# Reordering the first projection phase on the scalar and GPSIMD engines, and moving the gate-row stores from the sync queue to the GPSIMD queue

A Trainium2 kernel in raw Bass, reviewed for correctness before it was run.

## The reference

~~~python
import math
import jax, jax.numpy as jnp
from jax import lax
import numpy as np
D_MODEL = 2048
BATCH = 1
SEQ = 512
DEPTH = 1
HEAD_DIM = 128
D_MIX = D_MODEL
D_CONV = D_MIX // 4
D_FOX = (3 * D_MIX) // 8
D_NSA = D_MIX - D_CONV - D_FOX
H_FOX = D_FOX // HEAD_DIM
H_NSA = D_NSA // HEAD_DIM
NSA_KV_HEADS = 2
NSA_GROUP = H_NSA // NSA_KV_HEADS
NSA_KV_DIM = NSA_KV_HEADS * HEAD_DIM
CONV_WIDTH = 3
Q_BLOCK = 128
CMP_LEN = 32
CMP_STRIDE = 16
CMP_HIDDEN = 256
SEL_LEN = 64
SEL_TOPK = 16
WINDOW = 512
REL_BUCKETS = 32
REL_MAX_DIST = 128
NORM_EPS = 1e-6
NEG_BIG = -1e30
FORCED_SCORE = 1e4
N_IN = 4 * D_CONV + 4 * D_FOX + H_FOX + 2 * D_NSA + 6 * NSA_KV_DIM + 3 * H_NSA
kernel_name = "hybrid_conv_fox_nsa_trunk"
def _split_sizes():
    return ([D_CONV] * 4
            + [D_FOX] * 3 + [H_FOX, D_FOX]
            + [D_NSA] + [NSA_KV_DIM] * 6
            + [3 * H_NSA, D_NSA])
def _split_columns(proj):
    pts, acc = [], 0
    for w in _split_sizes()[:-1]:
        acc += w
        pts.append(acc)
    return jnp.split(proj, pts, axis=-1)
def _rms_norm(x, g):
    xf = x.astype(jnp.float32)
    y = xf * lax.rsqrt(jnp.mean(xf * xf, axis=-1, keepdims=True) + NORM_EPS)
    return (y * g.astype(jnp.float32)).astype(x.dtype)
def _t5_bucket(dist):
    max_exact = REL_BUCKETS // 2
    n = jnp.maximum(dist, 0)
    nf = jnp.maximum(n, max_exact).astype(jnp.float32)
    large = max_exact + (jnp.log(nf / max_exact) / math.log(REL_MAX_DIST / max_exact)
                         * (REL_BUCKETS - max_exact)).astype(jnp.int32)
    return jnp.where(n < max_exact, n, jnp.minimum(large, REL_BUCKETS - 1))
def _short_conv(u, gate_b, gate_c, conv_w):
    y = gate_c * u
    s = y.shape[1]
    yp = jnp.pad(y, ((0, 0), (CONV_WIDTH - 1, 0), (0, 0)))
    z = sum(conv_w[j] * yp[:, j:j + s] for j in range(CONV_WIDTH))
    return gate_b * z
def _forgetting_attention(q, k, v, f_logit, b_f):
    b, s, h, _ = q.shape
    scale = HEAD_DIM ** -0.5
    log_f = jax.nn.log_sigmoid(f_logit.astype(jnp.float32) + b_f.astype(jnp.float32))
    cum = lax.cumsum(log_f, axis=1).swapaxes(1, 2)
    nb = s // Q_BLOCK
    qb = q.reshape(b, nb, Q_BLOCK, h, HEAD_DIM).swapaxes(0, 1)
    cq = cum.reshape(b, h, nb, Q_BLOCK).transpose(2, 0, 1, 3)
    kpos = jnp.arange(s)
    def block(args):
        i, qi, ci = args
        qpos = i * Q_BLOCK + jnp.arange(Q_BLOCK)
        sc = jnp.einsum('bqhd,bkhd->bhqk', qi, k, preferred_element_type=jnp.float32) * scale
        sc = sc + ci[..., :, None] - cum[:, :, None, :]
        sc = jnp.where(kpos[None, :] <= qpos[:, None], sc, -jnp.inf)
        p = jax.nn.softmax(sc, axis=-1)
        return jnp.einsum('bhqk,bkhd->bqhd', p.astype(v.dtype), v)
    out = lax.map(block, (jnp.arange(nb), qb, cq))
    return out.swapaxes(0, 1).reshape(b, s, h * HEAD_DIM)
def _compress(kv, pe, w1, w2, blk_idx):
    b, _, g, _ = kv.shape
    n = blk_idx.shape[0]
    blocks = kv[:, blk_idx] + pe[:, None, :]
    flat = blocks.transpose(0, 1, 3, 2, 4).reshape(b, n, g, CMP_LEN * HEAD_DIM)
    return jax.nn.silu(flat @ w1) @ w2
def _native_sparse_attention(q, kc, vc, ks, vs, kw, vw, g_logit,
                             pe_k, w1_k, w2_k, pe_v, w1_v, w2_v, rel_bias):
    b, s = q.shape[:2]
    g_, r_ = NSA_KV_HEADS, NSA_GROUP
    scale = HEAD_DIM ** -0.5
    q = q.reshape(b, s, g_, r_, HEAD_DIM)
    kc, vc, ks, vs, kw, vw = [t.reshape(b, s, g_, HEAD_DIM) for t in (kc, vc, ks, vs, kw, vw)]
    n_cmp = (s - CMP_LEN) // CMP_STRIDE + 1
    blk_idx = np.arange(n_cmp)[:, None] * CMP_STRIDE + np.arange(CMP_LEN)[None, :]
    cmp_end = jnp.asarray(blk_idx[:, -1], dtype=jnp.int32)
    k_cmp = _compress(kc, pe_k, w1_k, w2_k, blk_idx)
    v_cmp = _compress(vc, pe_v, w1_v, w2_v, blk_idx)
    n_sel = s // SEL_LEN
    k_top = min(SEL_TOPK, n_sel)
    sel_start = np.arange(n_sel) * SEL_LEN
    c_lo = np.arange(n_cmp)[:, None] * CMP_STRIDE
    overlap = (c_lo < sel_start[None, :] + SEL_LEN) & (c_lo + CMP_LEN > sel_start[None, :])
    cmp_to_sel = jnp.asarray(overlap, dtype=jnp.float32)
    ks_blk = ks.reshape(b, n_sel, SEL_LEN, g_, HEAD_DIM).transpose(0, 3, 1, 2, 4)
    vs_blk = vs.reshape(b, n_sel, SEL_LEN, g_, HEAD_DIM).transpose(0, 3, 1, 2, 4)
    kw_pad = jnp.pad(kw, ((0, 0), (WINDOW, 0), (0, 0), (0, 0)))
    vw_pad = jnp.pad(vw, ((0, 0), (WINDOW, 0), (0, 0), (0, 0)))
    bias_tab = rel_bias.reshape(REL_BUCKETS, g_, r_).transpose(1, 2, 0)
    gates = jax.nn.sigmoid(g_logit.astype(jnp.float32)).reshape(b, s, g_, r_, 3)
    nb = s // Q_BLOCK
    qb = q.reshape(b, nb, Q_BLOCK, g_, r_, HEAD_DIM).swapaxes(0, 1)
    gb = gates.reshape(b, nb, Q_BLOCK, g_, r_, 3).swapaxes(0, 1)
    bidx = jnp.arange(b)[:, None, None, None]
    gidx = jnp.arange(g_)[None, :, None, None]
    g6 = jnp.arange(g_)[None, :, None, None, None, None]
    r6 = jnp.arange(r_)[None, None, :, None, None, None]
    sel_j = jnp.arange(n_sel)
    def block(args):
        i, qi, gi = args
        qpos = i * Q_BLOCK + jnp.arange(Q_BLOCK)
        s_c = jnp.einsum('bqgrd,bngd->bgrqn', qi, k_cmp, preferred_element_type=jnp.float32) * scale
        s_c = s_c + bias_tab[:, :, _t5_bucket(qpos[:, None] - cmp_end[None, :])]
        mask_c = cmp_end[None, :] <= qpos[:, None]
        p_c = jax.nn.softmax(jnp.where(mask_c, s_c, NEG_BIG), axis=-1)
        p_c = jnp.where(jnp.any(mask_c, axis=-1)[:, None], p_c, 0.0)
        o_c = jnp.einsum('bgrqn,bngd->bqgrd', p_c.astype(v_cmp.dtype), v_cmp)
        imp = jnp.einsum('bgrqn,nm->bgqm', p_c, cmp_to_sel)
        own = qpos // SEL_LEN
        eligible = sel_j[None, :] * SEL_LEN <= qpos[:, None]
        forced = ((sel_j[None, :] == 0) | (sel_j[None, :] == own[:, None])
                  | (sel_j[None, :] == own[:, None] - 1))
        score = jnp.where(eligible, jnp.where(forced, FORCED_SCORE, imp), -1.0)
        top_val, top_idx = lax.top_k(score, k_top)
        k_sel = ks_blk[bidx, gidx, top_idx]
        v_sel = vs_blk[bidx, gidx, top_idx]
        pos_sel = top_idx[..., None] * SEL_LEN + jnp.arange(SEL_LEN)
        dist_s = qpos[None, None, :, None, None] - pos_sel
        mask_s = (dist_s >= 0) & (top_val >= 0.0)[..., None]
        s_s = jnp.einsum('bqgrd,bgqkld->bgrqkl', qi, k_sel, preferred_element_type=jnp.float32) * scale
        s_s = s_s + bias_tab[g6, r6, _t5_bucket(dist_s)[:, :, None]]
        s_s = jnp.where(mask_s[:, :, None], s_s, NEG_BIG).reshape(b, g_, r_, Q_BLOCK, k_top * SEL_LEN)
        p_s = jax.nn.softmax(s_s, axis=-1).reshape(b, g_, r_, Q_BLOCK, k_top, SEL_LEN)
        o_s = jnp.einsum('bgrqkl,bgqkld->bqgrd', p_s.astype(v_sel.dtype), v_sel)
        k_win = lax.dynamic_slice_in_dim(kw_pad, i * Q_BLOCK, WINDOW + Q_BLOCK, axis=1)
        v_win = lax.dynamic_slice_in_dim(vw_pad, i * Q_BLOCK, WINDOW + Q_BLOCK, axis=1)
        kpos = i * Q_BLOCK - WINDOW + jnp.arange(WINDOW + Q_BLOCK)
        dist_w = qpos[:, None] - kpos[None, :]
        mask_w = (dist_w >= 0) & (dist_w < WINDOW) & (kpos[None, :] >= 0)
        s_w = jnp.einsum('bqgrd,bkgd->bgrqk', qi, k_win, preferred_element_type=jnp.float32) * scale
        s_w = s_w + bias_tab[:, :, _t5_bucket(dist_w)]
        p_w = jax.nn.softmax(jnp.where(mask_w, s_w, NEG_BIG), axis=-1)
        o_w = jnp.einsum('bgrqk,bkgd->bqgrd', p_w.astype(v_win.dtype), v_win)
        out = gi[..., 0:1] * o_c + gi[..., 1:2] * o_s + gi[..., 2:3] * o_w
        return out.astype(qi.dtype)
    out = lax.map(block, (jnp.arange(nb), qb, gb))
    return out.swapaxes(0, 1).reshape(b, s, H_NSA * HEAD_DIM)
def setup_inputs(seed: int = 0) -> dict:
    key = jax.random.key(seed)
    ks = jax.random.split(key, 18)
    f32 = jnp.float32
    def nrm(k, shape, sc):
        return jax.random.normal(k, shape, f32) * sc
    flat_cmp = CMP_LEN * HEAD_DIM
    return {
        'x': nrm(ks[0], (BATCH, SEQ, D_MODEL), 1.0),
        'c': nrm(ks[1], (BATCH, D_MODEL), 1.0),
        'w_ada': nrm(ks[2], (DEPTH, D_MODEL, 3 * D_MODEL), 0.5 * D_MODEL ** -0.5),
        'b_ada': nrm(ks[3], (DEPTH, 3 * D_MODEL), 0.02),
        'pre_norm': 1.0 + nrm(ks[4], (DEPTH, D_MODEL), 0.05),
        'post_norm': 1.0 + nrm(ks[5], (DEPTH, D_MODEL), 0.05),
        'w_in': nrm(ks[6], (DEPTH, D_MODEL, N_IN), D_MODEL ** -0.5),
        'b_forget': jax.random.uniform(ks[7], (DEPTH, H_FOX), f32, 1.0, 4.0),
        'conv_w': nrm(ks[8], (DEPTH, CONV_WIDTH, D_CONV), CONV_WIDTH ** -0.5),
        'cmp_pe_k': nrm(ks[9], (DEPTH, CMP_LEN, HEAD_DIM), 0.5),
        'cmp_w1_k': nrm(ks[10], (DEPTH, flat_cmp, CMP_HIDDEN), flat_cmp ** -0.5),
        'cmp_w2_k': nrm(ks[11], (DEPTH, CMP_HIDDEN, HEAD_DIM), 2.0 * CMP_HIDDEN ** -0.5),
        'cmp_pe_v': nrm(ks[12], (DEPTH, CMP_LEN, HEAD_DIM), 0.5),
        'cmp_w1_v': nrm(ks[13], (DEPTH, flat_cmp, CMP_HIDDEN), flat_cmp ** -0.5),
        'cmp_w2_v': nrm(ks[14], (DEPTH, CMP_HIDDEN, HEAD_DIM), 2.0 * CMP_HIDDEN ** -0.5),
        'w_out': nrm(ks[15], (DEPTH, D_MIX, D_MODEL), D_MIX ** -0.5),
        'rel_bias': nrm(ks[16], (REL_BUCKETS, H_NSA), 0.5),
    }
def reference(x, c, w_ada, b_ada, pre_norm, post_norm, w_in, b_forget, conv_w,
              cmp_pe_k, cmp_w1_k, cmp_w2_k, cmp_pe_v, cmp_w1_v, cmp_w2_v, w_out, rel_bias):
    b, s, _ = x.shape
    c_act = jax.nn.silu(c)
    for l in range(DEPTH):
        mod = c_act @ w_ada[l] + b_ada[l]
        shift, scale, gate = jnp.split(mod, 3, axis=-1)
        h = _rms_norm(x, pre_norm[l]) * (1.0 + scale[:, None]) + shift[:, None]
        proj = h @ w_in[l]
        (u_a, gb_a, gc_a, z_a,
         q_f, k_f, v_f, f_f, z_f,
         q_n, kc_n, vc_n, ks_n, vs_n, kw_n, vw_n, g_n, z_n) = _split_columns(proj)
        y_a = _short_conv(u_a, gb_a, gc_a, conv_w[l])
        y_f = _forgetting_attention(q_f.reshape(b, s, H_FOX, HEAD_DIM),
                                    k_f.reshape(b, s, H_FOX, HEAD_DIM),
                                    v_f.reshape(b, s, H_FOX, HEAD_DIM),
                                    f_f, b_forget[l])
        y_n = _native_sparse_attention(q_n, kc_n, vc_n, ks_n, vs_n, kw_n, vw_n, g_n,
                                       cmp_pe_k[l], cmp_w1_k[l], cmp_w2_k[l],
                                       cmp_pe_v[l], cmp_w1_v[l], cmp_w2_v[l], rel_bias)
        y = jnp.concatenate([y_a * jax.nn.silu(z_a),
                             y_f * jax.nn.silu(z_f),
                             y_n * jax.nn.silu(z_n)], axis=-1) @ w_out[l]
        x = x + gate[:, None] * _rms_norm(y, post_norm[l])
    return x
_drawn_inputs = setup_inputs
def setup_inputs(seed=0):
    import zlib
    import numpy as np
    out = dict(_drawn_inputs(seed))
    spreads = {}
    factors = {'post_norm': 3.658, 'cmp_pe_k': 3.112}
    for name, (base, spread) in spreads.items():
        noise = np.random.default_rng([zlib.crc32(name.encode()), seed]).standard_normal(out[name].shape)
        drawn = base * np.exp(spread * noise) if base else spread * noise
        out[name] = __import__('jax').numpy.asarray(drawn.astype(out[name].dtype))
    for name, factor in factors.items():
        out[name] = (out[name] * factor).astype(out[name].dtype)
    return out
~~~

## The kernel before

This version passed the check below.

Parts that the change does not touch are left out, as marked.

~~~python
from contextlib import ExitStack
import numpy as np
import concourse.bass as bass
from concourse import mybir
F32 = mybir.dt.float32
F32R = mybir.dt.float32r
ALU = mybir.AluOpType
ACT = mybir.ActivationFunctionType
AX = mybir.AxisListType
P = 128
D = 2048
S = 512
KT = D // P
ST = S // P
HD = 128
D_CONV = D // 4
D_FOX = 3 * D // 8
D_NSA = D - D_CONV - D_FOX
HF = D_FOX // HD
HN = D_NSA // HD
KVG = 2
CT = D_CONV // P
CW = 3
CMP_LEN, CMP_STRIDE, CMP_HID = 32, 16, 256
NC = (S - CMP_LEN) // CMP_STRIDE + 1
CPAD = 32
BUCKETS, MAX_DIST = 32, 128
EPS = 1e-6
NEG = -1e30
SCALE = HD ** -0.5
U_A = 0
GB_A, GC_A, Z_A = D_CONV, 2 * D_CONV, 3 * D_CONV
Q_F = 4 * D_CONV
K_F, V_F = Q_F + D_FOX, Q_F + 2 * D_FOX
F_F = Q_F + 3 * D_FOX
Z_F = F_F + HF
Q_N = Z_F + D_FOX
KV = KVG * HD
KC, VC, KS, VS, KW, VW = (Q_N + D_NSA + i * KV for i in range(6))
G_N = VW + KV
Z_N = G_N + 3 * HN
N_IN = Z_N + D_NSA
R_C, R_PRE, R_ADA, R_CONV, R_POST = 0, KT, 2 * KT, 5 * KT, 5 * KT + CW * CT
R_ALL = R_POST + KT
PANEL = [(V_F, 512, 0), (V_F + 512, D_FOX + HF - 512, 512), (VS, KV, D_FOX + HF),
         (VW, KV + 3 * HN, D_FOX + HF + KV)]
PW = sum(n for _, n, _ in PANEL)
PF, PVS, PVW, PG = D_FOX, D_FOX + HF, D_FOX + HF + KV, D_FOX + HF + 2 * KV
SLOT = 1120
NRAW, NSPLIT, NADA = 4, 4, 4
VEC = S + P
SW = [(b + 1) * P for b in range(ST)]
SO = [sum(SW[:b]) for b in range(ST)]
SALL = sum(SW)
TW = [S - k * P for k in range(ST)]
TO = [sum(TW[:k]) for k in range(ST)]
# ... lines 57 to 65 left out
TILES, JOBS = tiles_and_jobs()
NT = len(TILES)
CMP_TILES, CMP_PER = 4, 4
EARLY = 4
LATE = 8
Y_FIRST = 4
OUT_ORDER = [k for k in range(KT) if k != CT - 1] + [CT - 1]
# ... lines 73 to 102 left out
UNITS, N_FIRST, FIRST_AT, AT, HALF_AT, CMP_AT = weight_units()
NU = len(UNITS)
FIRST_LATE = NU - LATE
N_PANEL = AT[0] - N_FIRST
def layer_program(nc, x, c, w_ada, b_ada, pre_norm, post_norm, w_in, b_forget, conv_w,
                  pe_k, w1_k, w2_k, pe_v, w1_v, w2_v, w_out, rel_bias, consts, onehot, out):
    ctx = ExitStack()
    with ctx:
        top = [ctx.enter_context(nc.sbuf_tensor("arena", [P, 56960], F32))]
# ... lines 112 to 178 left out
        t5_dram = nc.dram_tensor("t5_rows", [HN, VEC], F32, kind="Internal").ap()
        gate_dram = nc.dram_tensor("gate_row", [1, D], F32, kind="Internal").ap()
        t5_wide = nc.dram_tensor("t5_wide", [HN, P, VEC], F32, kind="Internal").ap()
        bank = [ctx.enter_context(nc.psum_tensor(f"bank{i}", [P, S], F32)) for i in range(8)]
        ACC = [bank[2], bank[3]]
        SB = [bank[6], bank[6], bank[5], bank[4]]
        SBO = [CPAD, 2 * CPAD + SW[0], CPAD, 0]
        SC = [bank[6][:, 0:NC], bank[6][:, CPAD + SW[0]:CPAD + SW[0] + NC], bank[5][:, 0:NC],
              bank[6][:, 2 * CPAD + SW[0] + SW[1]:2 * CPAD + SW[0] + SW[1] + NC]]
        T0, T1, OB = bank[0], bank[1], bank[7]
        YB = [bank[i] for i in (1, 2, 7, 3, 4, 5, 6, 0)]
        def sem(name):
            return ctx.enter_context(nc.semaphore(name))
# ... lines 192 to 241 left out
        def y_of(kind, i):
            return {"za": i, "zf": CT + i, "zn": CT + HF + i}[kind]
        def partial(t):
            kind, i = TILES[t]
            return {"kw": kw[:, i % KVG, :], "u": u_sb[:, :], "gc": conv_y[:, CW - 1:]}[kind]
        def lo_of(u):
            return (first_lo, u + 1) if u < N_FIRST else (lo_done, u + 1 - N_FIRST)
        def split(u):
            n = UNITS[u][2]
            if u >= FIRST_LATE:
# ... lines 252 to 254 left out
        def _(sp):
# ... lines 256 to 278 left out
            def weight_unit(u):
                kind, where, n = UNITS[u]
                if u >= NRAW:
                    sp.wait_ge(*lo_of(u - NRAW))
                dst = w_raw[:, u % NRAW, 0:n]
                if kind == "first":
                    src = w_in[0, where[0] * P:(where[0] + 1) * P, KC:KC + 3 * KV]
                elif kind == "panel":
                    b, k, step = where
                    c0, w, _ = PANEL[b]
                    dst = dst.rearrange("p (k n) -> p k n", k=step)
                    src = w_in[0, k * P:(k + step) * P, c0:c0 + w].rearrange("(k p) n -> p k n", p=P)
                elif kind == "tile":
                    (name, i), half = TILES[where[0]], where[1]
                    c0, n_k = COL0[name] + i * P, KT // 2
                    dst = dst.rearrange("p (k n) -> p k n", k=n_k)
                    src = w_in[0, half * n_k * P:(half + 1) * n_k * P, c0:c0 + P].rearrange(
                        "(k p) n -> p k n", p=P)
                elif kind == "cmp":
                    w1, q = (w1_k, w1_v)[where[0] // 8], where[0] % 8
                    dst = dst.rearrange("p (k n) -> p k n", k=4)
                    src = w1[0, q * S:(q + 1) * S, :].rearrange("(k p) n -> p k n", p=P)
                else:
                    half, k = where
                    src = w_out[0, k * P:(k + 1) * P, half * D // 2:(half + 1) * D // 2]
                sp.dma_start(dst, src).then_inc(raw_in[u % NRAW], 16)
            for chunk in range(D // 256):
                for q in range(4):
                    ada_unit(4 * chunk + q)
                if chunk == 0:
                    sp.dma_start(oneh[:, :], onehot).then_inc(misc_in, 16)
                    sp.dma_start(rel[:, :], rel_bias).then_inc(misc_in, 16)
                    sp.dma_start(bf[:, :], b_forget.broadcast_to([P, HF])).then_inc(misc_in, 16)
                    sp.dma_start(w2[:, 0, :, :], w2_k[0].rearrange("(k p) n -> p k n", p=P)).then_inc(misc_in, 16)
                    sp.dma_start(w2[:, 1, :, :], w2_v[0].rearrange("(k p) n -> p k n", p=P)).then_inc(misc_in, 16)
                for u in range(FIRST_AT[2 * chunk], (FIRST_AT + [N_FIRST] * 2)[2 * chunk + 2]):
                    weight_unit(u)
            sp.wait_ge(vec_done, 1)
            sp.dma_start(t5_dram, vec[:, :]).then_inc(t5_out, 16)
            def gate_store(n):
                sp.wait_ge(mod_read, D // 256 + n + 1)
                sp.dma_start(gate_dram[:, n * S:(n + 1) * S], (pcT, sq_out)[n % 2][0:1, :]).then_inc(row_out[n % 2], 16)
            for i in range(N_PANEL):
                weight_unit(N_FIRST + i)
                if i < 16:
                    ada_unit(4 * (D // 256) + i)
                if i >= 10 and (i - 10) % 3 == 0 and (i - 10) // 3 < 4:
                    gate_store((i - 10) // 3)
                if i == 2:
                    sp.wait_ge(t5_out, 16)
                    sp.dma_start(t5_wide, bass.AP(tensor=t5_dram.tensor, offset=0,
                                                  ap=[[VEC, HN], [0, P], [1, VEC]])).then_inc(t5_out, 16)
            sp.wait_ge(t5_out, 32)
            for i in range(2):
                sp.wait_ge(row_out[i], 32)
            def bias_load(h):
                if h >= 2:
                    sp.wait_ge(nmx_done, 3 * (h - 2) + 2)
                    sp.wait_ge(bias_c_done, h - 1)
                src = bass.AP(tensor=t5_wide.tensor, offset=h * P * VEC + P - 1, ap=[[VEC - 1, P], [1, S]])
                sp.dma_start(bias_t[:, h % 2, :], src).then_inc(bias_in[h % 2], 16)
            bias_load(0)
            for t in range(NT):
                if (t + 2) % 7 == 0 and (t + 2) // 7 < HN:
                    bias_load((t + 2) // 7)
                for u in range(AT[t], AT[t + 1]):
                    weight_unit(u)
            for u in range(AT[NT], NU):
                weight_unit(u)
            sp.wait_ge(*lo_of(NU - 1))
            for s in range(2):
                sp.dma_start(x_again[:, s, :], x[0, s * P:(s + 1) * P, :]).then_inc(xa_in[s], 16)
            for s in range(ST):
                for half in range(2):
                    cs = slice(half * D // 2, (half + 1) * D // 2)
                    sp.wait_ge(fin_done, 2 * s + half + 1)
                    sp.dma_start(out[0, s * P:(s + 1) * P, cs], fin[:, s % 2, cs]).then_inc(stored[s % 2], 16)
                if s + 2 < ST:
                    sp.dma_start(x_again[:, s % 2, :], x[0, (s + 2) * P:(s + 3) * P, :]).then_inc(xa_in[s % 2], 16)
            for i in range(2):
                sp.wait_ge(stored[i], 32 * (ST // 2))
        @block.tensor
        def _(pe):
            def exact(dst, a_hi, a_lo, b_hi, b_lo, first, last):
                pe.matmul(dst, a_hi, b_hi, start=first, stop=False)
                pe.matmul(dst, a_hi, b_lo, start=False, stop=False)
                return pe.matmul(dst, a_lo, b_hi, start=False, stop=last)
            pe.wait_ge(const_in, 16)
# ... lines 367 to 370 left out
            def modulation(chunk):
                pe.wait_ge(acc_done, chunk + 1)
                pe.wait_ge(cols_done, 1)
                if chunk >= 1:
                    pe.wait_ge(mod_read, chunk)
                for j in range(4):
                    mm = pe.matmul(bank[7][:, 4 * chunk + j:4 * chunk + j + 1],
                                   acc[:, chunk % 2, j * P:(j + 1) * P], ones[:, 0:1], start=True, stop=True)
                mm.then_inc(mod_mm, 1)
            def gate_row(chunk):
                pe.wait_ge(acc_done, chunk + 1)
                pe.wait_ge(mod_read, chunk)
                pe.matmul(bank[7][0:1, :], ones[:, 0:1], acc[:, chunk % 2, :], start=True, stop=True).then_inc(mod_mm, 1)
            for s in range(ST):
                pe.wait_ge(xn_done, s + 1)
            for k in range(KT):
                if k >= 6:
                    pe.wait_ge(xT_act, k - 5)
                for s in range(ST):
                    mm = pe.transpose(bank[k % 6][:, s * P:(s + 1) * P], x_sb[:, s, k * P:(k + 1) * P], ident)
# ... lines 391 to 394 left out
            for k in range(KT):
                pe.wait_ge(h_ready, k + 1)
                u = FIRST_AT[k]
                pe.wait_ge(*lo_of(u))
                if k == 0:
                    pe.wait_ge(xT_act, KT)
                hi, lo = split(u)
                for m in range(6):
                    cs = slice(m * P, (m + 1) * P)
                    mm = exact(bank[m][:, :], hi[:, cs], lo[:, cs], h_hi[:, k, :], h_lo[:, k, :],
                               k == 0, k == KT - 1)
                mm.then_inc(unit_used, 1)
                if k % 2 == 0 and k // 2 + 1 < D // 256:
                    modulation(k // 2 + 1)
                e = next((t for t in range(EARLY) if HALF_AT[t, 0] == u + 1), None)
                if e is not None:
# ... lines 411 to 413 left out
                    else:
                        pe.wait_ge(early_act, e)
                    hi, lo = split(u + 1)
                    for i in range(KT // 2):
                        cs = slice(i * P, (i + 1) * P)
                        mm = exact(bank[6][:, :], hi[:, cs], lo[:, cs], h_hi[:, i, :], h_lo[:, i, :],
                                   i == 0, i == KT // 2 - 1)
                    mm.then_inc(unit_used, 1)
            u = N_FIRST
            gate_chunk = D // 256
            for b, (_, n, _) in enumerate(PANEL):
                step = 2 if n > 280 else 4
                for k0 in range(0, KT, step):
                    pe.wait_ge(*lo_of(u))
                    hi, lo = split(u)
                    for k in range(k0, k0 + step):
                        ws = slice((k - k0) * n, (k - k0 + 1) * n)
                        for s in range(ST):
                            a = ST * b + s
                            if k == 0:
# ... lines 434 to 438 left out
                                elif a == 6:
                                    pe.wait_ge(early_act, EARLY)
                                elif (a - 7) % 2 == 0:
                                    pe.wait_ge(val_act, (a - 7) // 2 + 1)
# ... lines 443 to 445 left out
                            mm = exact(bank[a % 7][:, 0:n], h_hi[:, k, ps], h_lo[:, k, ps], hi[:, ws], lo[:, ws],
                                       k == 0, k == KT - 1)
                    mm.then_inc(unit_used, 1)
                    u += 1
                    if (u - N_FIRST) % 4 == 1 and u - N_FIRST > 4 and gate_chunk < D // 256 + 4:
                        gate_row(gate_chunk)
                        gate_chunk += 1
            def compress(q):
# ... lines 454 to 457 left out
                for i in range(4):
                    cs = slice(i * CMP_HID, (i + 1) * CMP_HID)
                    mm = exact(bank[4 + q // 8][0:66, 0:CMP_HID], blk_hi[:, q % 2, i, :], blk_lo[:, q % 2, i, :],
                               hi[:, cs], lo[:, cs], q % 8 == 0 and i == 0, q % 8 == 7 and i == 3)
                mm.then_inc(unit_used, 1)
            def hidden_T():
                pe.wait_ge(hid_done, 1)
# ... lines 465 to 557 left out
            for t in range(NT):
# ... lines 559 to 563 left out
                for half in range(2):
# ... lines 565 to 571 left out
                    if t >= EARLY or half == 1:
# ... lines 573 to 575 left out
                        for i in range(KT // 2):
                            k, cs = half * KT // 2 + i, slice(i * P, (i + 1) * P)
                            mm = exact(ACC[t % 2][:, :], hi[:, cs], lo[:, cs], h_hi[:, k, :], h_lo[:, k, :],
                                       k == (0 if t >= EARLY else KT // 2), k == KT - 1)
                        mm.then_inc(unit_used, 1)
                    if half == 0:
                        if t == CMP_TILES:
# ... lines 583 to 621 left out
            for half in range(2):
                for i in range(KT if half == 0 else KT - LATE):
# ... lines 624 to 626 left out
                    for s in range(ST):
                        mm = out_step(half, i, s, u)
                    mm.then_inc(unit_used, 1)
            for s in range(ST):
                for i in range(KT - LATE, KT):
                    pe.wait_ge(*lo_of(AT[NT] + KT + i))
                    mm = out_step(1, i, s, AT[NT] + KT + i)
                mm.then_inc(y_mm, 1)
        @block.scalar
        def _(act):
            seq = [0]
            def fence(ins):
                seq[0] += 1
                ins.then_inc(act_seq, 1)
                act.wait_ge(act_seq, seq[0])
            def hi_half(u):
                act.wait_ge(raw_in[u % NRAW], 16 * (u // NRAW + 1))
                if NSPLIT <= u < FIRST_LATE:
                    act.wait_ge(unit_used, u - NSPLIT + 1)
                act.activation(split(u)[0], w_raw[:, u % NRAW, 0:UNITS[u][2]], ACT.Copy).then_inc(hi_done, 1)
            act.wait_ge(cols_done, 1)
            act.activation(c_tmp[:, :], cols_a[:, R_C:R_C + KT], ACT.Exp, scale=-1.0).then_inc(c_exp, 1)
            act.wait_ge(c_exp, 1)
            act.preload_act_table(ACT.Sqrt)
            act.wait_ge(stat_v, 1)
            for s in range(ST):
                act.wait_ge(x_in[s], 16)
                act.activation(xT[:, 4 * s:4 * s + 4, :].rearrange("p k n -> p (k n)"), x_sb[:, s, :], ACT.Square,
                               accum_out=stat[:, s:s + 1]).then_inc(x_sq, 1)
            act.wait_ge(x_sq, ST)
            act.activation(rstd[:, :], stat[:, :], ACT.Sqrt, scale=1.0 / D, bias=eps_c[:, :]).then_inc(x_std, 1)
            for k in range(KT):
                act.wait_ge(xT_mm, k + 1)
                act.activation(xT[:, k, :], bank[k % 6][:, :], ACT.Copy).then_inc(xT_act, 1)
            for k in range(KT):
                if k == 0:
                    act.wait_ge(xT_act, KT)
                for u in range(FIRST_AT[k], (FIRST_AT + [N_FIRST])[k + 1]):
                    hi_half(u)
                act.wait_ge(mod_done, k // 2 + 1)
                if k >= 2:
                    act.wait_ge(h_ready, k - 1)
                act.activation(xmix[:, k % 2, :], xT[:, k, :], ACT.Identity, scale=mod_sc[:, k:k + 1],
                               bias=mod_sh[:, k:k + 1]).then_inc(h_full, 1)
                act.wait_ge(h_full, k + 1)
                act.activation(h_hi[:, k, :], xmix[:, k % 2, :], ACT.Copy).then_inc(h_rounded, 1)
                e = next((t for t in range(EARLY) if HALF_AT[t, 0] == FIRST_AT[k] - 1), None)
                if e is not None:
                    act.wait_ge(unit_used, HALF_AT[e, 0] + 1)
                    act.activation(partial(e), bank[6][:, :], ACT.Copy).then_inc(early_act, 1)
            hi_half(N_FIRST)
            act.wait_ge(unit_used, N_FIRST)
            for m in range(0, 6, 2):
                dst = kvc[:, m, :] if m < 4 else ks[:, m - 4, CPAD:]
                act.activation(dst, bank[m][:, :], ACT.Copy).then_inc(first_act, 1)
            def panel_out(a):
                b, s = a // ST, a % ST
                act.activation(vals[:, s, PANEL[b][2]:PANEL[b][2] + PANEL[b][1]], bank[a % 7][:, 0:PANEL[b][1]],
                               ACT.Copy).then_inc(val_act, 1)
            u, done = N_FIRST + 1, N_FIRST
            for b, (_, n, _) in enumerate(PANEL):
                done += 8 if n > 280 else 4
                while u < done + 2:
                    hi_half(u)
                    u += 1
                act.wait_ge(unit_used, done)
                for s in range(0, ST, 2):
                    panel_out(ST * b + s)
            act.wait_ge(val_act, 2 * len(PANEL))
            act.wait_ge(val_dve, 2 * len(PANEL))
            act.activation(gate[:, :, :], vals[:, :, PG:PG + 3 * HN], ACT.Exp, scale=-1.0).then_inc(gate_exp, 1)
            act.wait_ge(f_abs, 1)
            act.activation(fe[:, :, :], fe[:, :, :], ACT.Exp, scale=-1.0).then_inc(f_exp, 1)
            act.wait_ge(f_exp, 1)
            act.activation(fe[:, :, :], fe[:, :, :], ACT.Ln, bias=one_c[:, :]).then_inc(f_ln, 1)
            def tile_out(t):
                kind, i = TILES[t]
                if not on_act(t) and kind not in ("zn", "zf", "za"):
                    return
                act.wait_ge(unit_used, HALF_AT[t, 1] + 1)
                src = ACC[t % 2][:, :]
                if kind == "qn":
                    if i >= 1:
                        act.wait_ge(s_mm, 3 * (i - 1) + 2)
                    ins = act.activation(qn[:, :], src, ACT.Copy, scale=SCALE)
                elif kind == "qf":
                    if i >= 1:
                        act.wait_ge(s_mm, 3 * i)
                    ins = act.activation(qf[:, :], src, ACT.Copy, scale=SCALE)
                elif kind == "kf":
                    if i >= 1:
# ... lines 718 to 722 left out
                else:
                    z = z_order.index(t)
                    if z >= 1:
                        act.wait_ge(*taken[z_order[z - 1]])
                    act.activation(e_sb[:, :], src, ACT.Exp, scale=-1.0).then_inc(z_exp, 1)
                    return
                ins.then_inc(tile_act, 1)
            def y_hi(i):
                act.activation(h_hi[:, OUT_ORDER[i], :], yT[:, OUT_ORDER[i], :], ACT.Copy).then_inc(yh_hi, 1)
            for t in range(NT + 1):
                if t < NT:
# ... lines 734 to 738 left out
                if t == CMP_TILES:
                    act.wait_ge(unit_used, AT[CMP_TILES])
                    for w in range(2):
                        ins = act.activation(hid[:, w, :], bank[4 + w][0:2 * NC, 0:CMP_HID], ACT.Exp, scale=-1.0)
                    ins.then_inc(hid_exp, 1)
                if t == CMP_TILES + 1:
                    act.wait_ge(kvcmp_mm, 1)
                    act.activation(ks[:, :, 0:NC], bank[4][:, 0:2 * NC].rearrange("p (g n) -> p g n", g=KVG),
                                   ACT.Copy).then_inc(kc_act, 1)
                for j, (kind, g, at_t) in enumerate(JOBS):
                    if t == at_t + 2:
                        act.wait_ge(t_mm, 2 * j + 1)
                        if j >= 1:
                            act.wait_ge(o_mm, (j // 3) * 2 + (kind == "fox")) if kind != "win" else act.wait_ge(
                                t_mm, 2 * j + 1)
                        act.activation(probT[:, TO[0]:TO[1]], T0[:, :], ACT.Copy).then_inc(pT_act, 1)
                        if kind == "sel":
                            act.wait_ge(cumb_mm, g + 1)
# ... lines 757 to 775 left out
                for j, (_, g, at_t) in enumerate(JOBS):
                    if t == at_t + 2:
                        act.wait_ge(t_mm, 2 * j + 2)
                        act.activation(probT[:, TO[2]:SALL], T0[:, 0:SALL - TO[2]], ACT.Copy).then_inc(pT_act, 1)
                if t == NT - 1:
                    act.wait_ge(unit_used, HALF_AT[t, 0] + 1)
                    act.wait_ge(o_done, 2 * HN)
                    for i in range(Y_FIRST):
                        y_hi(i)
            u = AT[NT] + 2
            act.wait_ge(unit_used, AT[NT])
            for i in range(Y_FIRST, KT):
                if OUT_ORDER[i] == CT - 1:
                    act.wait_ge(*taken[index["za", CT - 1]])
                y_hi(i)
                if i == Y_FIRST + 1:
                    for slot in range(2):
                        act.wait_ge(row_out[slot], 32)
                    act.dma_start(g_bc[:, :], gate_dram.broadcast_to([P, D])).then_inc(g_in, 16)
                if i % 3 == 2 and u < AT[NT] + NSPLIT:
                    hi_half(u)
# ... lines 797 to 805 left out
            for s in range(ST):
                act.wait_ge(y_mm, 2 * s + 1)
                act.activation(y_half[:, s, 0:S], YB[2 * s][:, :], ACT.Copy).then_inc(y_act, 1)
            while u < FIRST_LATE:
                hi_half(u)
                u += 1
            act.wait_ge(y_ready, KT)
            while u < NU:
                hi_half(u)
                u += 1
            act.wait_ge(unit_used, FIRST_LATE)
            act.wait_ge(*lo_of(NU - 1))
            for s in range(ST):
# ... lines 819 to 824 left out
            for s in range(ST):
                act.wait_ge(y_mm, 2 * ST - 1 + s + 1)
                fence(act.activation(sq_out[:, :], YB[2 * s][:, :], ACT.Square, accum_out=sq[:, s, 1:2]))
                act.activation(sq_out[:, :], YB[2 * s + 1][:, :], ACT.Square, accum_out=sq[:, s, 2:3]).then_inc(y_sq, 1)
                act.wait_ge(y_tot, s + 1)
                act.activation(rs2[:, s:s + 1], tot[:, s:s + 1], ACT.Sqrt, scale=1.0 / D, bias=eps_c[:, :]).then_inc(y_std, 1)
        @block.vector
        def _(dve):
            seq = [0]
            def fence(ins):
                seq[0] += 1
                ins.then_inc(dve_seq, 1)
                dve.wait_ge(dve_seq, seq[0])
            def lo_half(u):
                n = UNITS[u][2]
                hi, lo = split(u)
                dve.wait_ge(hi_done, u + 1)
                dve.tensor_tensor(lo, w_raw[:, u % NRAW, 0:n], hi.bitcast(F32), ALU.subtract).then_inc(lo_done, 1)
            def reciprocal_of_one_plus(dst, src):
                fence(dve.tensor_scalar(dst, src, 1.0, None, ALU.add))
# ... lines 845 to 880 left out
            def make_h(chunk):
# ... lines 882 to 884 left out
                dve.tensor_tensor(mod_sh[:, k], bank[7][:, m0:m0 + 2], cols_a[:, R_ADA + 2 * chunk:R_ADA + 2 * chunk + 2],
                                  ALU.add)
                dve.tensor_tensor(mod_sc[:, k], bank[7][:, m0 + 2:m0 + 4], b1[:, k], ALU.add).then_inc(mod_read, 1)
                dve.wait_ge(mod_read, chunk + 1)
                dve.tensor_tensor(mod_sc[:, k], mod_sc[:, k], cols_a[:, R_PRE + 2 * chunk:R_PRE + 2 * chunk + 2],
                                  ALU.mult).then_inc(mod_done, 1)
            dve.wait_ge(x_std, 1)
            fence(dve.reciprocal(rstd[:, :], rstd[:, :]))
            for s in range(ST):
                dve.tensor_scalar(x_sb[:, s, :], x_sb[:, s, :], rstd[:, s:s + 1], None, ALU.mult).then_inc(xn_done, 1)
            modulate(0)
            fence(dve.memset(vec[:, S:VEC], NEG))
# ... lines 897 to 902 left out
            lo_half(N_FIRST)
            dve.wait_ge(unit_used, N_FIRST)
            for m in range(1, 6, 2):
                dst = kvc[:, m, :] if m < 4 else ks[:, m - 4, CPAD:]
                dve.tensor_copy(dst, bank[m][:, :]).then_inc(first_dve, 1)
            def gate_chunk(i):
                chunk = D // 256 + i
                dve.wait_ge(mod_mm, chunk + 1)
                if i >= 2:
                    dve.wait_ge(row_out[i % 2], 16)
                dve.tensor_copy((pcT, sq_out)[i % 2][0:1, :], bank[7][0:1, :]).then_inc(mod_read, 1)
            def panel_out(a):
                b, s = a // ST, a % ST
# ... lines 916 to 918 left out
            for b, (_, n, _) in enumerate(PANEL):
                done += 8 if n > 280 else 4
                while u < done + 2:
# ... lines 922 to 926 left out
                    if (u - N_FIRST) % 4 == 3 and read < chunks and u - N_FIRST > 6:
                        gate_chunk(read)
                        read += 1
                dve.wait_ge(unit_used, done)
                for s in range(1, ST, 2):
                    panel_out(ST * b + s)
# ... lines 933 to 947 left out
            dve.wait_ge(f_ln, 1)
            dve.tensor_tensor(fl[:, :, :], fl[:, :, :], fe[:, :, :], ALU.subtract).then_inc(logf_done, 1)
            def tile_out(t):
                kind, i = TILES[t]
# ... lines 952 to 959 left out
                elif kind in ("kw", "u") and t < EARLY:
                    dve.wait_ge(unit_used, HALF_AT[t, 1] + 1)
                    dve.tensor_tensor(partial(t), src, partial(t), ALU.add).then_inc(tile_dve, 1)
                    dve.wait_ge(*taken[t])
                elif kind == "gc":
                    dve.wait_ge(unit_used, HALF_AT[t, 1] + 1)
                    dve.wait_ge(*taken[index["u", i]])
                    y0 = CW - 1
# ... lines 968 to 977 left out
                elif kind == "gb":
                    dve.wait_ge(unit_used, HALF_AT[t, 1] + 1)
                    dve.tensor_tensor(conv_z[:, :], src, conv_z[:, :], ALU.mult).then_inc(tile_dve, 1)
                    dve.wait_ge(*taken[t])
            def softmax_in(j):
# ... lines 983 to 996 left out
                if kind == "sel":
# ... lines 998 to 1000 left out
                    fence(ins)
                dve.tensor_scalar(nmx[:, :], mx[:, :], -1.0, None, ALU.mult).then_inc(nmx_done, 1)
                if kind == "sel":
                    fence(dve.tensor_reduce(rr[:, :], pc[:, :, :], AX.X, ALU.max))
# ... lines 1005 to 1027 left out
            def y_lo(i):
                k = OUT_ORDER[i]
                dve.wait_ge(yh_hi, i + 1)
                dve.tensor_tensor(h_lo[:, k, :], yT[:, k, :], h_hi[:, k, :].bitcast(F32), ALU.subtract).then_inc(y_ready, 1)
            for t in range(NT + 1):
                if t < NT:
# ... lines 1034 to 1078 left out
                for j, (kind, g, at_t) in enumerate(JOBS):
                    if t == at_t + 1:
                        softmax_out(j)
                    if t == at_t + 2 and kind == "sel":
                        dve.wait_ge(t_mm, 2 * j + 2)
                        dve.tensor_copy(pcT[:, :], T1[0:NC, :]).then_inc(pcT_dve, 1)
                if t == NT - 1:
                    for i in range(Y_FIRST):
                        y_lo(i)
            u = AT[NT] + 2
            for i in range(Y_FIRST, KT):
                y_lo(i)
                if i % 3 == 2 and u < AT[NT] + NSPLIT:
                    lo_half(u)
                    u += 1
            while u < AT[NT] + KT + 2:
                lo_half(u)
                u += 1
            dve.wait_ge(g_done, 1)
            for s in range(ST):
                dve.wait_ge(y_mm, 2 * s + 2) if s < ST - 1 else dve.wait_ge(unit_used, AT[NT] + KT)
                dve.tensor_copy(y_half[:, s, S:2 * S], YB[2 * s + 1][:, :]).then_inc(y_dve, 1)
            while u < NU:
                lo_half(u)
                u += 1
            for s in range(ST):
                for n in range(2):
                    if n == 0:
                        dve.wait_ge(y_sq, s + 1)
                        dve.tensor_reduce(tot[:, s:s + 1], sq[:, s, :], AX.X, ALU.add).then_inc(y_tot, 1)
                        if s >= 2:
                            dve.wait_ge(stored[s % 2], 32 * (s // 2))
                    cs = slice(D // 2 + n * S, D // 2 + (n + 1) * S)
                    dve.wait_ge(g_done, 1)
                    ins = dve.tensor_tensor(fin[:, s % 2, cs], YB[2 * s + n][:, :], g_bc[:, cs], ALU.mult)
                fence(ins)
                dve.wait_ge(y_std, s + 1)
                fence(dve.reciprocal(rs3[:, s:s + 1], rs2[:, s:s + 1]))
                r = rs3[:, s:s + 1]
                dve.wait_ge(xa_in[s % 2], 16 * (s // 2 + 1))
                dve.wait_ge(yg_done, s + 1)
                dve.scalar_tensor_tensor(out=fin[:, s % 2, 0:D // 2], in0=y_half[:, s, :], scalar=r,
                                         in1=x_again[:, s % 2, 0:D // 2], op0=ALU.mult, op1=ALU.add).then_inc(fin_done, 1)
                dve.scalar_tensor_tensor(out=fin[:, s % 2, D // 2:], in0=fin[:, s % 2, D // 2:], scalar=r,
                                         in1=x_again[:, s % 2, D // 2:], op0=ALU.mult, op1=ALU.add).then_inc(fin_done, 1)
        @block.gpsimd
        def _(pool):
            seq = [0]
            def fence(ins):
                seq[0] += 1
                ins.then_inc(pool_seq, 1)
                pool.wait_ge(pool_seq, seq[0])
            for k in range(KT):
                for u in range(FIRST_AT[k], (FIRST_AT + [N_FIRST])[k + 1]):
                    pool.wait_ge(hi_done, u + 1)
                    n = UNITS[u][2]
                    hi, lo = split(u)
                    pool.tensor_tensor(lo, w_raw[:, u % NRAW, 0:n], hi.bitcast(F32), ALU.subtract).then_inc(first_lo, 1)
                pool.wait_ge(h_rounded, k + 1)
                pool.tensor_tensor(h_lo[:, k, :], xmix[:, k % 2, :], h_hi[:, k, :].bitcast(F32), ALU.subtract) \
                    .then_inc(h_ready, 1)
            pool.wait_ge(first_act, 3)
            pool.wait_ge(first_dve, 3)
            fence(pool.memset(blk_hi[:, :, :, 2 * NC:].bitcast(F32), 0.0))
            fence(pool.memset(blk_lo[:, :, :, 2 * NC:].bitcast(F32), 0.0))
            for q in range(16):
                w, l0 = q // 8, q % 8 * 4
                a, r = divmod(l0, CMP_STRIDE)
                kv = kvc[:, 2 * w:2 * w + 2, :].rearrange("p g (n s) -> p s g n", s=CMP_STRIDE)
                fence(pool.tensor_tensor(
                    blk[:, :, :].rearrange("p l (g n) -> p l g n", g=2), kv[:, r:r + 4, :, a:a + NC],
                    pe_cols[:, w, l0:l0 + 4].rearrange("p (l g n) -> p l g n", g=1, n=1).to_broadcast([P, 4, 2, NC]),
                    ALU.add))
                if q >= 2:
                    pool.wait_ge(unit_used, CMP_AT[q - 2] + 1)
                fence(pool.tensor_copy(blk_hi[:, q % 2, :, 0:2 * NC], blk[:, :, :]))
                pool.tensor_tensor(blk_lo[:, q % 2, :, 0:2 * NC], blk[:, :, :],
                                   blk_hi[:, q % 2, :, 0:2 * NC].bitcast(F32), ALU.subtract).then_inc(blk_done, 1)
                pool.wait_ge(blk_done, q + 1)
            for g in range(HN):
                pool.wait_ge(bias_in[g % 2], 16 * (g // 2 + 1))
                if g >= 1:
                    pool.wait_ge(nmx_done, 3 * (g - 1) + 1)
                fence(pool.memset(bias_c[:, :, :], NEG))
                for b in range(ST):
                    n = min(NC, (P // CMP_STRIDE) * (b + 1) - 1)
                    u0 = S - (b + 1) * P + CMP_LEN - 1
                    ins = pool.tensor_copy(bias_c[:, b, 0:n],
                                           bias_t[:, g % 2, u0:u0 + (n - 1) * CMP_STRIDE + 1:CMP_STRIDE])
                ins.then_inc(bias_c_done, 1)
                pool.wait_ge(d_act, g + 1)
                for b in range(ST):
                    o = SO[b] + b * P
                    ins = pool.affine_select(out=dbias[:, o:o + P], in_=dbias[:, o:o + P], compare_op=ALU.is_ge,
                                             fill=NEG, base=0, pattern=[[-1, P]], channel_multiplier=1)
                ins.then_inc(d_done, 1)
            pool.wait_ge(g_in, 48)
            fence(pool.tensor_tensor(g_bc[:, :], g_bc[:, :], y_half[:, 0:2, :].rearrange("p s n -> p (s n)"), ALU.add))
            pool.tensor_tensor(g_bc[:, :], g_bc[:, :], y_half[:, 2:4, :].rearrange("p s n -> p (s n)"),
                               ALU.mult).then_inc(g_done, 1)
            pool.wait_ge(g_done, 1)
            for s in range(ST):
                pool.wait_ge(yh_sq, s + 1)
                pool.tensor_tensor(y_half[:, s, :], y_half[:, s, :], g_bc[:, 0:D // 2], ALU.mult).then_inc(yg_done, 1)
def bias_buckets():
    half = BUCKETS // 2
# ... lines 1185 to 1194 left out
_INS = ["x", "c", "w_ada", "b_ada", "pre_norm", "post_norm", "w_in", "b_forget", "conv_w", "cmp_pe_k",
        "cmp_w1_k", "cmp_w2_k", "cmp_pe_v", "cmp_w1_v", "cmp_w2_v", "w_out", "rel_bias"]
def kernel(**inputs):
# ... lines 1198 to 1202 left out
    args = [nc.dram_tensor(name, a.shape, mybir.dt.from_np(a.dtype), kind="ExternalInput").ap()
            for name, a in arrays.items()]
    out = nc.dram_tensor("out", [1, S, D], F32, kind="ExternalOutput").ap()
# ... lines 1206 to 1209 left out
~~~

## The change

The change shortens the first projection phase and keeps the sync queue free to stream weights. The scalar engine now works chunk by chunk: it rounds the chunk's weights, then produces its two rows of `h`, and for later chunks it drains the early tile and takes the odd weight unit afterwards. GPSIMD computes the low halves in the matching order. The four gate-row stores move to GPSIMD's queue at `q == 2`, where that engine would soon wait for the compression units anyway, so the sync engine no longer stops for them.

~~~diff
--- before.py
+++ after.py
@@ -314,24 +314,17 @@
                 for u in range(FIRST_AT[2 * chunk], (FIRST_AT + [N_FIRST] * 2)[2 * chunk + 2]):
                     weight_unit(u)
             sp.wait_ge(vec_done, 1)
             sp.dma_start(t5_dram, vec[:, :]).then_inc(t5_out, 16)
-            def gate_store(n):
-                sp.wait_ge(mod_read, D // 256 + n + 1)
-                sp.dma_start(gate_dram[:, n * S:(n + 1) * S], (pcT, sq_out)[n % 2][0:1, :]).then_inc(row_out[n % 2], 16)
             for i in range(N_PANEL):
                 weight_unit(N_FIRST + i)
                 if i < 16:
                     ada_unit(4 * (D // 256) + i)
-                if i >= 10 and (i - 10) % 3 == 0 and (i - 10) // 3 < 4:
-                    gate_store((i - 10) // 3)
                 if i == 2:
                     sp.wait_ge(t5_out, 16)
                     sp.dma_start(t5_wide, bass.AP(tensor=t5_dram.tensor, offset=0,
                                                   ap=[[VEC, HN], [0, P], [1, VEC]])).then_inc(t5_out, 16)
             sp.wait_ge(t5_out, 32)
-            for i in range(2):
-                sp.wait_ge(row_out[i], 32)
             def bias_load(h):
                 if h >= 2:
                     sp.wait_ge(nmx_done, 3 * (h - 2) + 2)
                     sp.wait_ge(bias_c_done, h - 1)
@@ -657,24 +650,30 @@
             act.activation(rstd[:, :], stat[:, :], ACT.Sqrt, scale=1.0 / D, bias=eps_c[:, :]).then_inc(x_std, 1)
             for k in range(KT):
                 act.wait_ge(xT_mm, k + 1)
                 act.activation(xT[:, k, :], bank[k % 6][:, :], ACT.Copy).then_inc(xT_act, 1)
-            for k in range(KT):
-                if k == 0:
-                    act.wait_ge(xT_act, KT)
-                for u in range(FIRST_AT[k], (FIRST_AT + [N_FIRST])[k + 1]):
+            def early_out(e):
+                act.wait_ge(unit_used, HALF_AT[e, 0] + 1)
+                act.activation(partial(e), bank[6][:, :], ACT.Copy).then_inc(early_act, 1)
+            act.wait_ge(xT_act, KT)
+            for chunk in range(D // 256):
+                e = chunk - D // 512 - 1
+                for u in range(FIRST_AT[2 * chunk], FIRST_AT[2 * chunk + 1]):
                     hi_half(u)
-                act.wait_ge(mod_done, k // 2 + 1)
-                if k >= 2:
-                    act.wait_ge(h_ready, k - 1)
-                act.activation(xmix[:, k % 2, :], xT[:, k, :], ACT.Identity, scale=mod_sc[:, k:k + 1],
-                               bias=mod_sh[:, k:k + 1]).then_inc(h_full, 1)
-                act.wait_ge(h_full, k + 1)
-                act.activation(h_hi[:, k, :], xmix[:, k % 2, :], ACT.Copy).then_inc(h_rounded, 1)
-                e = next((t for t in range(EARLY) if HALF_AT[t, 0] == FIRST_AT[k] - 1), None)
-                if e is not None:
-                    act.wait_ge(unit_used, HALF_AT[e, 0] + 1)
-                    act.activation(partial(e), bank[6][:, :], ACT.Copy).then_inc(early_act, 1)
+                if e < 0:
+                    hi_half(FIRST_AT[2 * chunk + 1])
+                act.wait_ge(mod_done, chunk + 1)
+                for k in (2 * chunk, 2 * chunk + 1):
+                    if k >= 2:
+                        act.wait_ge(h_ready, k - 1)
+                    act.activation(xmix[:, k % 2, :], xT[:, k, :], ACT.Identity, scale=mod_sc[:, k:k + 1],
+                                   bias=mod_sh[:, k:k + 1]).then_inc(h_full, 1)
+                    act.wait_ge(h_full, k + 1)
+                    act.activation(h_hi[:, k, :], xmix[:, k % 2, :], ACT.Copy).then_inc(h_rounded, 1)
+                if e >= 0:
+                    early_out(e)
+                    hi_half(FIRST_AT[2 * chunk + 1])
+            early_out(EARLY - 1)
             hi_half(N_FIRST)
             act.wait_ge(unit_used, N_FIRST)
             for m in range(0, 6, 2):
                 dst = kvc[:, m, :] if m < 4 else ks[:, m - 4, CPAD:]
@@ -1127,22 +1126,34 @@
             def fence(ins):
                 seq[0] += 1
                 ins.then_inc(pool_seq, 1)
                 pool.wait_ge(pool_seq, seq[0])
+            def lo_half(u):
+                pool.wait_ge(hi_done, u + 1)
+                hi, lo = split(u)
+                pool.tensor_tensor(lo, w_raw[:, u % NRAW, 0:UNITS[u][2]], hi.bitcast(F32),
+                                   ALU.subtract).then_inc(first_lo, 1)
             for k in range(KT):
-                for u in range(FIRST_AT[k], (FIRST_AT + [N_FIRST])[k + 1]):
-                    pool.wait_ge(hi_done, u + 1)
-                    n = UNITS[u][2]
-                    hi, lo = split(u)
-                    pool.tensor_tensor(lo, w_raw[:, u % NRAW, 0:n], hi.bitcast(F32), ALU.subtract).then_inc(first_lo, 1)
+                late = k % 2 == 1 and k // 2 > D // 512
+                if not late:
+                    lo_half(FIRST_AT[k])
                 pool.wait_ge(h_rounded, k + 1)
                 pool.tensor_tensor(h_lo[:, k, :], xmix[:, k % 2, :], h_hi[:, k, :].bitcast(F32), ALU.subtract) \
                     .then_inc(h_ready, 1)
+                if late:
+                    lo_half(FIRST_AT[k])
+                elif FIRST_AT[k] + 1 < (FIRST_AT + [N_FIRST])[k + 1]:
+                    lo_half(FIRST_AT[k] + 1)
             pool.wait_ge(first_act, 3)
             pool.wait_ge(first_dve, 3)
             fence(pool.memset(blk_hi[:, :, :, 2 * NC:].bitcast(F32), 0.0))
             fence(pool.memset(blk_lo[:, :, :, 2 * NC:].bitcast(F32), 0.0))
             for q in range(16):
+                if q == 2:
+                    for i in range(4):
+                        pool.wait_ge(mod_read, D // 256 + i + 1)
+                        pool.dma_start(gate_dram[:, i * S:(i + 1) * S], (pcT, sq_out)[i % 2][0:1, :]) \
+                            .then_inc(row_out[i % 2], 16)
                 w, l0 = q // 8, q % 8 * 4
                 a, r = divmod(l0, CMP_STRIDE)
                 kv = kvc[:, 2 * w:2 * w + 2, :].rearrange("p g (n s) -> p s g n", s=CMP_STRIDE)
                 fence(pool.tensor_tensor(
~~~

## The check

The check is the build for the chip, then a run in the instruction-level simulator with its race detector on. The run must end, and the outputs must be finite and agree with the reference within bounds. The ways it can end:

A. it passes
B. a data race: two accesses to the same memory (SBUF, PSUM or DRAM) that nothing orders, a PSUM bank conflict among them
C. a semaphore race: a wait that different increments can meet, or an increment or clear that is not ordered with a wait and can change what the wait sees
D. deadlock or hang: instructions wait on each other for ever, whether the build finds the cycle, the simulator stops, or the run times out
E. NaN or inf turns up in an output or on the way
F. wrong values: finite, but they differ from the reference by more than the check allows
G. a read of memory that was never written or still holds another tile's data, or an access out of bounds
H. the build refuses the kernel: no space, an operand or instruction that the hardware rules do not allow, or a check of the builder such as low-precision accumulation
I. the chip stops the program with an error

## The review, before the run

**Unit order.** The new scalar loop handles every unit only if the early halves follow k = 8, 10, 12, 14. The old `FIRST_AT[k] - 1` test allows that placement, and `e = chunk - D // 512 - 1` agrees with it. The units are then first 0–8, early0 = 9, 10, 11, early1 = 12, 13, 14, early2 = 15, 16, 17, early3 = 18, 19.
- Scalar calls `hi_half` as 8, 9, 10; 11, 12, 13; 14, 15, 16; 17, 18, 19; 20.
- GPSIMD calls `lo_half` as 8, 9, 10, 11, 12, 13 and so on, with 13, 16, 19 late.
- Both are monotone, so `hi_done` and `first_lo` still name units.

**Deadlock in the first phase.**
- `hi_half(12)` needs `unit_used` 9, which is k = 8; its `h` comes from chunk 4.
- `hi_half(18)` needs `unit_used` 15, which is k = 12, from chunk 6.
- The load of unit 13 needs `first_lo` 10. That is lo 9, now after `h_lo(8)`, and it needs only `mod_done` 5.
- The load of unit 16 needs lo 12, after `h_lo(10)`, and it needs `mod_done` 6.
- `early_out(0)` precedes PE's early1, which waits `early_act` 1; `early_out(3)` needs lo 18, issued after `h_lo(14)`.
- No cycle was found.

**Buffers in the first phase.** Split slots are still guarded by `unit_used`, raw slots by `lo_of`, and `xmix` by `h_ready, k - 1`. Bank 6 is guarded by `early_act`, including `pe.wait_ge(early_act, EARLY)` at a == 6. These are safe.

**Gate stores, progress.** GPSIMD reaches `q == 2` after `first_act` and `first_dve`; trips 0 and 1 have no `unit_used` wait. It issues rows 0 and 1. Row 0's completion lets `gate_chunk(2)` pass `row_out[0] >= 16`, and row 1's lets `gate_chunk(3)` pass. PE's `gate_row(11)` waits `mod_read` 11 and is fed the same way. The panel phase needs nothing from GPSIMD beyond this, so there is no hang. Rows 0 and 2 share a semaphore but are never in flight together, so the value 16 is unambiguous.

**Gate stores, buffer reuse: least trusted.** Row 2 is read from `pcT[0:1, :]` and row 3 from `sq_out[0:1, :]`. Their completions raise `row_out[0]` and `row_out[1]` to 32.

The removed lines `for i in range(2): sp.wait_ge(row_out[i], 32)` stood before every tile weight load. They therefore ordered tile weights, the tile matmuls, `t_mm` and the vector engine's later work after those reads.

In the tile loop the vector engine executes `dve.wait_ge(t_mm, 2 * j + 2)` and then `dve.tensor_copy(pcT[:, :], T1[0:NC, :])`. That write covers partition 0 of `pcT`.
- The vector engine's visible wait on `row_out[0]` is only for 16, which is row 0.
- GPSIMD waits `mod_read` before issuing row 2 but never waits for its completion. Issue orders nothing about the read; the Trainium skill's "DMA: Bandwidth & Descriptors" makes the full semaphore count the proof of completion.
- The only visible wait for 32 is on the scalar engine in the output phase, long after the first "sel" job. It protects `sq_out` and the reload into `g_bc`, but not `pcT`.

The store will very likely finish first in time, so values should be right. A happens-before detector still sees a DMA read and a vector write of the same bytes with no chain between them. Only a wait in the omitted vector lines could close this, or one in omitted lines of an engine whose increments the vector engine waits for.

**Second doubt, the build.** The arena takes 56960 × 4 = 227,840 of 229,376 bytes per partition. The Trainium skill's "SBUF — State Buffer" leaves about 208 KiB after the software-DMA descriptor scratch, so that scratch must have been shrunk. GPSIMD now issues the only visible software-generated DMAs. Each row is only 2 KiB contiguous and needs few descriptors, but a zero-sized scratch would be refused.

**Numerics.** Arithmetic is unchanged; only order and queue differ.

Chances: A 0.19, B 0.57, C 0.03, D 0.04, E 0.01, F 0.02, G 0.01, H 0.12, I 0.01.

Forecast: B

## The result

The version failed with a data race.

~~~text
RaceCondition: Single-core race (core 0)
WRITE(hid_86) without proper synchronization with prior op READ(sq_out_82) that updates row_out1 to 32, but this WRITE only waited on row_out1 >= 16. The prior op is SDMA packets on SWDGE queue 0 (qPoolDynamic) engines 0,1,2,3,4,5,6,7,8,9,10,11,12,13,14,15 (#3 on engine 0).
Prior Instruction I-9023 :  PL DMACopy wait:S[mod_read]>=12 out=[dt.float32@gate_row_set+1536:[[32, 16], [1, 1], [1, 32]]] in=[dt.float32@sq_out_82_set:[[512, 1], [32, 16], [1, 32]]] queue=qPoolDynamic mode=Copy oob_is_err=True cce_op=AluOpType.bypass single_packet=False ant_dge_precooked=False  update:S[row_out1]+=16
Current Instruction I-6448 : ACT Activation wait:S[unit_used]>=60 out=[dt.float32@hid_86_set:[[512, 62], [1, 256]]] in=[dt.float32@bank4_set:[[512, 62], [1, 256]], 0, -1, 0] func=ActivationFunctionType.Exp 
~~~

## The repair

A later version passed the same check. Against the failing version:

~~~diff
--- before.py
+++ after.py
@@ -1147,18 +1147,20 @@
             pool.wait_ge(first_dve, 3)
             fence(pool.memset(blk_hi[:, :, :, 2 * NC:].bitcast(F32), 0.0))
             fence(pool.memset(blk_lo[:, :, :, 2 * NC:].bitcast(F32), 0.0))
             for q in range(16):
                 if q == 2:
                     for i in range(4):
                         pool.wait_ge(mod_read, D // 256 + i + 1)
                         pool.dma_start(gate_dram[:, i * S:(i + 1) * S], (pcT, sq_out)[i % 2][0:1, :]) \
                             .then_inc(row_out[i % 2], 16)
+                    for slot in range(2):
+                        pool.wait_ge(row_out[slot], 32)
                 w, l0 = q // 8, q % 8 * 4
                 a, r = divmod(l0, CMP_STRIDE)
                 kv = kvc[:, 2 * w:2 * w + 2, :].rearrange("p g (n s) -> p s g n", s=CMP_STRIDE)
                 fence(pool.tensor_tensor(
                     blk[:, :, :].rearrange("p l (g n) -> p l g n", g=2), kv[:, r:r + 4, :, a:a + NC],
                     pe_cols[:, w, l0:l0 + 4].rearrange("p (l g n) -> p l g n", g=1, n=1).to_broadcast([P, 4, 2, NC]),
                     ALU.add))
                 if q >= 2:
                     pool.wait_ge(unit_used, CMP_AT[q - 2] + 1)
~~~

## Why

**The fault.** The change moves the four gate-row stores from sync to GPSIMD. In doing so it deletes the one early wait on their completion: `for i in range(2): sp.wait_ge(row_out[i], 32)`. The new code issues the stores at `q == 2` and goes straight on to the next compression block. It waits for `mod_read` before each store and for nothing after it.

**Reading the message.** The prior instruction waits `S[mod_read]>=12`. That is `D // 256 + i + 1` = 8 + 3 + 1, so it is the fourth store, `i` = 3. The destination offset 1536 = 3 × 512 agrees. The store reads row 0 of `sq_out`, and with the second store (`i` = 1) it brings `row_out[1]` to 32.

The current instruction is the scalar engine's `hid` Exp. It reads `bank4`, so `w` = 0, covers 62 = 2 × NC partitions, and waits only `act.wait_ge(unit_used, AT[CMP_TILES])`, printed as 60. The detector reports the `hid` write against the `sq_out` read as a conflict over the same memory. The two names must therefore share bytes of the arena; the lines that carve it are left out.

**Where the 16 comes from.** In `gate_chunk(3)` the vector engine executes `dve.wait_ge(row_out[i % 2], 16)`, which proves the second store done. It then overwrites the row and raises `mod_read`. Its later work feeds the tensor engine and so `unit_used`, and the scalar engine inherits "`row_out1` >= 16". Nothing on any path to the Exp waits for 32. GPSIMD's program order puts its later work after the issue of the fourth store, which says nothing about when the DMA reads `sq_out`.

**Why the earlier version was clean.** Sync waited for both semaphores at 32 before it loaded any unit from `AT[0]` on (the early tile halves were loaded in the first phase). The units from `AT[0]` up to the sixtieth that `unit_used` counts came through those loads, so the Exp was ordered after all four reads.

**The repair.** GPSIMD now executes `pool.wait_ge(row_out[slot], 32)` for both slots before it builds block `q` = 2. Blocks 2 to 15, and their `blk_done` increments, therefore follow the end of the reads. The tensor engine multiplies those blocks, and the Exp reads the resulting banks 4 and 5. That restores the chain from DMA read through block, matmul and `unit_used` to Exp. The tensor engine's own wait for the blocks lies in left-out lines; the passing run supports it.

This is a cure, because the reader's full completion count now stands ahead of the overwrite. The `slot` = 1 wait removes the reported race. The `slot` = 0 wait orders the reads of `pcT` ahead of later work by the same chain. The reordering of the scalar and GPSIMD loops in the first phase is unchanged by the repair and took no part in this failure.

**Not settled.** Only one race is printed. The review's candidate, the vector engine's `pcT` copy in a "sel" job against the third store, would lack the same wait by the lines shown, but no run isolates it. A repair with only the `slot` = 1 wait is not run. The exact overlap of `hid` and `sq_out` is not printed.

## On a chip

Possibly: if the fourth store's read were still pending, Exp results could go into `gate_row` columns among 1536 to 2047 and spoil output features in the last quarter without any error. The Trainium skill's "DMA: Bandwidth & Descriptors" says that only the full completion count proves a DMA has finished, so nothing in the code excludes this. The Exp comes after all sixteen compression blocks, though, so the store would very probably be done by then, and no chip run is shown.

## The review in hindsight

The forecast and the mechanism were right. The deciding step was to ask what the removed lines had ordered: they "stood before every tile weight load" (exactly, every load from `AT[0]` on), and after their removal the only inherited value was 16. The message says the same.

The victim was different. The review wrote of the scalar engine's late wait for 32: "It protects `sq_out` and the reload into `g_bc`, but not `pcT`." That cleared `sq_out` by looking only for later uses of that name. The reported race is on `sq_out`'s bytes, written as `hid` at `t == CMP_TILES`, well before the output phase.

The layout that shows the overlap is left out, so the pair could not be named. Still, the printed `"arena"` allocation, one tensor of 56960 words, was a reason not to close `sq_out` by name. Likewise, "Only a wait in the omitted vector lines could close this" searched the `pcT` pair alone. The `pcT` race itself is neither confirmed nor refuted by the run.

## What to carry to other kernels

When a DMA moves to another engine's queue, list every wait on its semaphore that the old queue held and ask what each ordered downstream, including work that never names that semaphore. A wait on the value that makes the DMA's input ready orders only its issue; an engine that overwrites its source needs a chain that proves the read over, such as one from that DMA's own full completion count. An earlier multiple of 16 proves at most the earlier transfer, and not even that if both transfers can be in flight on the one semaphore. Where buffers are carved from one arena, look for overwriters by address and not by name.
